# A change to a kernel

A Trainium2 kernel in Tile for eight cores. Each change is traced through the code before it is run; then its result is given, and at the end why.

## The inputs

From the reference program:

~~~python
D_MODEL = 2048
BATCH = 1
SEQ = 512
DEPTH = 2
HEAD_DIM = 128
H_FOX = 6
H_DSA = 6
H_MEM = 4
D_FOX = H_FOX * HEAD_DIM
D_DSA = H_DSA * HEAD_DIM
D_MEMG = H_MEM * HEAD_DIM
D_MIX = D_FOX + D_DSA + D_MEMG
IDX_HEADS = 16
IDX_DIM = 64
INDEX_TOPK = 256
N_MEM = 256
Q_BLOCK = 128
ROPE_THETA = 10000.0
LN_EPS = 1e-5
ALPHA = (2 * DEPTH) ** 0.25
BETA = (8 * DEPTH) ** -0.25
NEG = -1e30
SPLITS = (
    D_FOX, D_FOX, D_FOX, D_FOX, H_FOX,
    D_DSA, D_DSA, D_DSA, D_DSA,
    IDX_HEADS * IDX_DIM, IDX_DIM, IDX_HEADS,
    D_MEMG, D_MEMG,
)
N_IN = sum(SPLITS)
kernel_name = "hybrid_fox_dsa_memory_deepnorm"
_drawn_inputs = setup_float32
def setup_float32(seed: int = 0) -> dict:
    key = jax.random.key(0)
    ks = jax.random.split(key, 8)
    x = jax.random.normal(ks[0], (BATCH, SEQ, D_MODEL), jnp.float32)
    mem = jax.random.normal(ks[1], (BATCH, N_MEM, D_MODEL), jnp.float32)
    w_in = jax.random.normal(ks[2], (DEPTH, D_MODEL, N_IN), jnp.float32) * D_MODEL ** -0.5
    b_forget = 3.0 + 0.5 * jax.random.normal(ks[3], (DEPTH, H_FOX), jnp.float32)
    w_mem_kv = jax.random.normal(ks[4], (DEPTH, D_MODEL, 2 * D_MEMG), jnp.float32) * D_MODEL ** -0.5
    w_out = jax.random.normal(ks[5], (DEPTH, D_MIX, D_MODEL), jnp.float32) * (D_MIX ** -0.5) * BETA
    ln_gain = 1.0 + 0.05 * jax.random.normal(ks[6], (DEPTH, D_MODEL), jnp.float32)
    ln_bias = 0.02 * jax.random.normal(ks[7], (DEPTH, D_MODEL), jnp.float32)
    return {"x": x, "mem": mem, "w_in": w_in, "b_forget": b_forget, "w_mem_kv": w_mem_kv,
            "w_out": w_out, "ln_gain": ln_gain, "ln_bias": ln_bias}
def setup_float32(seed=0):
    import zlib
    import numpy as np
    out = dict(_drawn_inputs(seed))
    spreads = {}
    factors = {'mem': 3.724, 'b_forget': 22.944, 'w_mem_kv': 3.653}
    for name, (base, spread) in spreads.items():
        noise = np.random.default_rng([zlib.crc32(name.encode()), seed]).standard_normal(out[name].shape)
        drawn = base * np.exp(spread * noise) if base else spread * noise
        out[name] = __import__('jax').numpy.asarray(drawn.astype(out[name].dtype))
    for name, factor in factors.items():
        out[name] = (out[name] * factor).astype(out[name].dtype)
    return out
def setup_inputs():
    return {k: jnp.asarray(v).astype(jnp.bfloat16) for k, v in setup_float32(0).items()}
~~~

## The kernel

This version passes the check below.

~~~python
import numpy as np
import ml_dtypes
import concourse.bass as bass
import concourse.tile as tile
from concourse import mybir
BF = mybir.dt.bfloat16
F32 = mybir.dt.float32
ALU = mybir.AluOpType
ACTF = mybir.ActivationFunctionType
AX = mybir.AxisListType
G8 = [list(range(8))]
NEG = -1e30
ALPHA = float((2 * 2) ** 0.25)
EPS = 1e-5
QSCALE = float(128 ** -0.5)
NK = (256, 256, 384, 512)
MSPAN = ((0, 256), (128, 256), (256, 384), (256, 512))
MOFF = (0, 256, 384, 512)
def input_shard_spec():
    return {}
def _tables():
    def tab(half):
        inv = (np.float32(10000.0) ** (-np.arange(half, dtype=np.float32) / np.float32(half))).astype(np.float32)
        ang = np.arange(512, dtype=np.float32)[:, None] * inv[None, :]
        c, s = np.cos(ang).T, np.sin(ang).T
        return np.concatenate([c, c], 0), np.concatenate([s, s], 0)
    c128, s128 = tab(64)
    c64, s64 = tab(32)
    c64, s64 = np.concatenate([c64, c64], 0), np.concatenate([s64, s64], 0)
    pos = np.arange(512)
    caus = np.where(pos[:, None] >= pos[None, :], 0.0, NEG).astype(np.float32)
    per = np.zeros((8, 128, 2432), np.float32)
    own = np.zeros((8, 128, 130), np.float32)
    for r in range(8):
        dsa = 3 <= r < 6
        per[r, :, 256:768] = c128 if dsa else 1.0
        per[r, :, 768:1280] = s128 if dsa else 0.0
        m = np.zeros((128, 4, 512), np.float32)
        if r < 6:
            m[:] = caus.reshape(4, 128, 512).transpose(1, 0, 2)
        else:
            m[:, :, 256:] = NEG
        if r < 3:
            for t in range(2):
                for part in range(3):
                    per[r, 32 * part + 2 * r + t, 2048 + t * 128:2048 + t * 128 + 128] = -1.0
        if dsa:
            per[r, :, 2304:2432] = np.eye(128, dtype=np.float32)
        for b, (m0, m1) in enumerate(MSPAN):
            per[r, :, 1280 + MOFF[b]:1280 + MOFF[b] + m1 - m0] = m[:, b, m0:m1]
        rows = (128 * np.arange(4)[:, None] + 16 * r + np.arange(16)[None, :]).reshape(-1)
        for kh in range(2):
            per[r, 64 * kh:64 * kh + 64, 0:256] = caus[rows, 256 * kh:256 * kh + 256]
        own[r, :, 0:64], own[r, :, 64:128] = c64[:, rows], s64[:, rows]
        own[r, :, 128], own[r, :, 129] = not dsa, QSCALE * (not dsa)
    bf = ml_dtypes.bfloat16
    return per.reshape(1024, -1).astype(bf), own.reshape(1024, 130)
def _consts():
    rm = np.zeros((128, 128), np.float32)
    r64 = np.zeros((128, 128), np.float32)
    for m in range(64):
        rm[m + 64, m] = -1.0
        rm[m, m + 64] = 1.0
    for b in (0, 64):
        for m in range(32):
            r64[b + m + 32, b + m] = -1.0
            r64[b + m, b + m + 32] = 1.0
    e = np.tile(np.eye(64, dtype=np.float32), (2, 1))
    i1 = np.eye(128, dtype=np.float32)
    hi = np.float32(ml_dtypes.bfloat16(1.0 / QSCALE))
    return np.concatenate([i1, rm, r64, -i1, -hi * i1, -(np.float32(1.0 / QSCALE) - hi) * i1, e], 1).astype(ml_dtypes.bfloat16)
def kernel(tc, ins, outs):
    nc = tc.nc
    x, mem, w_in = ins["x"], ins["mem"], ins["w_in"]
    b_f, w_mem, w_out = ins["b_forget"], ins["w_mem_kv"], ins["w_out"]
    ln_g, ln_b = ins["ln_gain"], ins["ln_bias"]
    out = outs[0]
    per_np, own_np = _tables()
    cst_d = nc.inline_tensor(_consts(), name="cst")
    per_d = nc.inline_tensor(per_np, name="per")
    otab_d = nc.inline_tensor(own_np, name="otab")
    pid = nc.sync.partition_id()
    col_off = nc.sync.snap(256 * pid)
    iq_off = nc.sync.snap(6150 + 128 * pid)
    pid128 = nc.sync.snap(128 * pid)
    ge3 = (pid + 5) // 8
    ge6 = (pid + 2) // 8
    q_off = nc.sync.snap(256 * pid + 2310 * ge3 + 3408 * ge6)
    g_off = nc.sync.snap(2304 + 256 * pid + 2310 * ge3 + 1616 * ge6)
    k_off = nc.sync.snap(768 + 256 * pid + 2310 * ge3)
    m_off = nc.sync.snap(256 * (pid % 2))
    pid32 = nc.sync.snap(32 * pid)
    pe_pid = nc.tensor.partition_id()
    dv_row = nc.vector.snap(16 * nc.vector.partition_id())
    pe_x = nc.tensor.snap(((pe_pid + 2) // 8) * 4096)
    with (
        tc.sbuf_pool(name="cst", bufs=1) as cp,
        tc.sbuf_pool(name="wts", bufs=1) as wp,
        tc.sbuf_pool(name="act", bufs=1) as ap,
        tc.sbuf_pool(name="wk2", bufs=2) as wk,
        tc.sbuf_pool(name="wk3", bufs=5) as wk3,
        tc.psum_pool(name="pmm", bufs=3) as pmm,
        tc.psum_pool(name="pss", bufs=2) as pss,
        tc.psum_pool(name="ppt", bufs=2) as ppt,
        tc.psum_pool(name="pms", bufs=1) as pms,
    ):
        dma = nc.sync.dma_start
        def put(cc, dsts, srcs, pat="R p f -> S p R f", sizes=None):
            sems = [T["free"].pop(0) for _ in dsts] if cc is T.get("cc") else cc.sems
            inc = [cc.remote_dma_broadcast_einops(d, s, remote_sem=q, repeat=pat, sizes=sizes) for q, d, s in zip(sems, dsts, srcs)]
            for q, n, d in zip(sems, inc, dsts):
                cc.wait_inc(q, n, acquire=[d])
        def gather(dsts, srcs, pat="R p f -> S p R f", sizes=None):
            with tc.collective(replica_groups=G8, shared_outs=list(dsts), sems=len(dsts)) as cc:
                put(cc, dsts, srcs, pat, sizes)
        def alltoall(dst, src):
            with tc.collective(replica_groups=G8, shared_outs=[dst[:]], sems=1) as cc:
                (rs,) = cc.sems
                inc = cc.remote_dma_broadcast_einops(dst[:], src[:], remote_sem=rs, rearrange="R p S f -> S p R f")
                cc.wait_inc(rs, inc, acquire=[dst[:]])
        def gated(ins_, on):
            if on is not None:
                tc.add_manual_dep(ins_.ins, on.ins.name, mybir.DependencyInfo(mybir.DependencyClass.Sync, mybir.DependencyReason.DATA), reason="dma order")
        vw = lambda a: a.rearrange("(t p) n -> p t n", p=128)
        def load(W, nm, l, on=None):
            wi = w_in[l]
            if nm == "sm":
                t = W[nm] = wp.tile([128, 16, 102], BF, name=f"wsm{l}")
                nc.gpsimd.memset(t[:, :, 80:96], 0.0)
                gated(dma(out=t[:, :, 0:80], in_=vw(w_in[l, :, 7174:7254])), on)
                gated(dma(out=t[:, :, 96:102], in_=vw(w_in[l, :, 3072:3078])), on)
            elif nm == "iq":
                t = W[nm] = wp.tile([128, 16, 128], BF, name=f"wiq{l}")
                gated(dma(out=t[:], in_=vw(w_in[l, :, bass.ds(iq_off, 128)])), on)
            elif nm == "o":
                t = W[nm] = wp.tile([128, 16, 256], BF, name="wo")
                gated(dma(out=t[:], in_=vw(w_out[l, :, bass.ds(col_off, 256)])), on)
            elif nm in "qg":
                t = W[nm] = wp.tile([128, 16, 256], BF, name=f"w{nm}{l}")
                gated(dma(out=t[:], in_=vw(w_in[l, :, bass.ds(q_off if nm == "q" else g_off, 256)])), on)
        def load_kv(W, l, on=None, what="kv"):
            for nm in what:
                W[nm] = wp.tile([128, 16, 256], BF, name=f"w{nm}")
            with tc.If(pid < 6) as cmp:
                for nm in what:
                    d = nm == "v"
                    gated(dma(out=W[nm][:], in_=vw(w_in[l, :, bass.ds(k_off + 768 * d, 256)])), on)
            with cmp.Else():
                for nm in what:
                    d = nm == "v"
                    gated(dma(out=W[nm][:], in_=vw(w_mem[l, :, bass.ds(m_off + 512 * d, 256)])), on)
        cst = cp.tile([128, 832], BF, name="cstt")
        dma(out=cst[:, 0:128], in_=cst_d[:, 0:128])
        xr = cp.tile([128, 4, 256], BF, name="xr")
        xv = x[0, :, bass.ds(col_off, 256)].rearrange("(b p) c -> p b c", p=128)
        for hf in range(2):
            dma(out=xr[:, 2 * hf:2 * hf + 2, :], in_=xv[:, 2 * hf:2 * hf + 2, :])
        ident, rm, r64, nident = (cst[:, i * 128:i * 128 + 128] for i in range(4))
        isq, e2 = cst[:, 512:768], cst[:, 768:832]
        WS = [{}, {}]
        bfc = cp.tile([128, 2], BF, name="bfc")
        otab = cp.tile([128, 130], F32, name="otabt")
        lof = otab[:, 128:130]
        mrow = cp.tile([32, 2048], BF, name="mrow")
        pcs = cp.tile([128, 1280], BF, name="pcs")
        cau2, cost, sint = pcs[:, 0:256], pcs[:, 256:768], pcs[:, 768:1280]
        per = cp.tile([128, 1152], BF, name="pert")
        flg = per[:, 1024:1152]
        gbc = cp.tile([128, 2, 2], BF, name="gbc")
        gbf = cp.tile([128, 2, 2], F32, name="gbf")
        gbr = cp.tile([128, 2, 256], BF, name="gbr")
        def ln_consts(on):
            for i, src in enumerate((ln_g, ln_b)):
                gated(dma(out=gbc[:, i, :], in_=src[0, bass.ds(col_off, 256)].rearrange("(j p) -> p j", p=128)), on)
                gated(dma(out=gbr[:, i, :], in_=src[1:2, bass.ds(col_off, 256)].to_broadcast([128, 256])), on)
        XM = [cp.tile([128, 2, 16, 256], BF, name=f"XM{hf}") for hf in range(2)]
        XF = [t[:].rearrange("p s t f -> p (s t f)") for t in XM]
        nc.gpsimd.memset(XM[1][:, 1], 0.0)
        bff = cp.tile([128, 2], F32, name="bff")
        ones6 = cp.tile([128, 1], F32, name="ones6")
        nc.vector.memset(ones6[:], 1.0)
        mhalf = cp.tile([128, 2], F32, name="mhalf")
        nc.vector.memset(mhalf[:], -0.5)
        qbd = cp.tile([128, 8, 128], BF, name="qbd")
        nc.vector.memset(qbd[:], 0.0)
        csp = cp.tile([128, 512], BF, name="csp")
        nc.vector.memset(csp[:], 0.0)
        smo = cp.tile([128, 64], F32, name="smo")
        nc.vector.memset(smo[:], 0.0)
        T = {}
        ORD = [(j, r) for j in range(2) for r in range(8)]
        fr = slice(64, 70)
        def spread(l, hf, xn):
            pt = [ppt.tile([128, 256], BF, name="xTps", tag="pt") for j in range(2)]
            xo = T["xo", l, hf] = ap.tile([128, 2, 256], BF, name=f"xo{l}{hf}")
            for j in range(2):
                for b in range(2):
                    mm = nc.tensor.transpose(pt[j][:, b * 128:b * 128 + 128], xn[:, b, j * 128:j * 128 + 128], ident)
                if l and j == 0:
                    nc.scalar.activation(out=xo[:, j, :], in_=pt[j][:], func=ACTF.Identity, scale=gbf[:, 0, j:j + 1], bias=gbf[:, 1, j:j + 1])
                elif l:
                    nc.vector.tensor_scalar(out=xo[:, j, :], in0=pt[j][:], scalar1=gbf[:, 0, j:j + 1], scalar2=gbf[:, 1, j:j + 1],
                                            op0=ALU.mult, op1=ALU.add)
                elif j == 0:
                    nc.scalar.copy(xo[:, j, :], pt[j][:])
                else:
                    nc.vector.tensor_copy(xo[:, j, :], pt[j][:])
            return mm
        def send(l, hfs):
            gather([XM[hf][:, 0, j * 8:j * 8 + 8, :] for hf in hfs for j in range(2)], [T["xo", l, hf][:, j, :] for hf in hfs for j in range(2)])
        def mem_T():
            ps = ppt.tile([128, 16, 32], BF, name="mTps", tag="pt")
            for j in range(2):
                for r in range(8):
                    mm = nc.tensor.transpose(ps[:, j * 8 + r, :], mrow[:, (2 * r + j) * 128:(2 * r + j) * 128 + 128], ident[0:32, 0:32])
            mo = ap.tile([128, 16, 32], BF, name="mTo", tag="xo10")
            nc.vector.tensor_copy(mo[:], ps[:])
            return mo, mm
        def mem_send(mo):
            gather([XM[0][:, 1, j * 8:j * 8 + 8, :].rearrange("p t (r f) -> p t r f", f=32) for j in range(2)],
                   [mo[:, j * 8:j * 8 + 8, :] for j in range(2)], "R p t f -> S p t R f")
        def small(l):
            W = WS[l]
            xw = ap.tile([128, 16, 64], BF, name="xw")
            pk = pss.tile([128, 512], F32, name="pk", tag="s")
            wsm = W["sm"]
            for hf in range(2):
                for j in range(2):
                    nc.vector.tensor_copy(xw[:, j * 8:j * 8 + 8, hf * 32:hf * 32 + 32].rearrange("p t (b q) -> p t b q", b=2),
                                          XM[hf][:, 0, j * 8:j * 8 + 8, :].rearrange("p t (b q) -> p t b q", b=2)[:, :, :, bass.ds(dv_row, 16)])
            for n, (j, r) in enumerate(ORD):
                xs = xw[:, j * 8 + r, :]
                mm = nc.tensor.matmul(pk[0:102, 0:64], wsm[:, 2 * r + j, :], xs, start=n == 0, stop=n == 15, skip_group_check=True)
            ikb = ap.tile([64, 64], BF, name="ikb")
            nc.scalar.copy(ikb[:], pk[0:64, 0:64])
            iwb = ap.tile([128, 64], BF, name="iwb")
            nc.scalar.copy(iwb[64:80, :], pk[64:80, 0:64])
            pk2 = pss.tile([128, 512], F32, name="pk2", tag="s")
            nc.tensor.matmul(pk2[0:64, 128:192], r64[0:64, 0:64], ikb[:], start=True, stop=True, skip_group_check=True)
            nc.tensor.matmul(pk2[0:64, 64:80], iwb[64:80, :], ident[64:80, 64:80], start=True, stop=True, skip_group_check=True)
            ika = ap.tile([64, 64], F32, name="ika")
            nc.vector.tensor_tensor(ika[:], pk[0:64, 0:64], otab[0:64, 0:64], op=ALU.mult)
            ikc = ap.tile([64, 64], F32, name="ikc")
            nc.vector.tensor_tensor(ikc[:], pk2[0:64, 128:192], otab[0:64, 64:128], op=ALU.mult)
            nc.vector.tensor_tensor(smo[0:64, :], ika[:], ikc[:], op=ALU.add)
            f6 = slice(96, 102)
            if l == 0:
                gated(nc.vector.tensor_copy(bff[96:102, :], bfc[96:102, :]), mm)
            zf = ap.tile([128, 64], F32, name="zf")
            nc.vector.tensor_scalar(out=zf[f6], in0=pk[f6, 0:64], scalar1=bff[f6, l:l + 1], scalar2=None, op0=ALU.add)
            za = ap.tile([128, 64], F32, name="za")
            nc.scalar.activation(out=za[f6], in_=zf[f6], func=ACTF.Abs)
            nc.scalar.activation(out=za[f6], in_=za[f6], func=ACTF.Exp, scale=-1.0)
            nc.scalar.activation(out=za[f6], in_=za[f6], func=ACTF.Ln, bias=1.0)
            nc.vector.scalar_tensor_tensor(out=smo[fr, :], in0=zf[f6], scalar=0.0, in1=za[f6], op0=ALU.min, op1=ALU.subtract)
            sma = T["sma", l] = ap.tile([128, 8, 64], F32, name="sma")
            gather([sma[:]], [smo[:]])
            wsl = ap.tile([128, 8], F32, name="wsl")
            iwv = pk2[0:64, 64:80].rearrange("p (j t) -> p t j", t=2)
            for t in range(2):
                nc.vector.tensor_copy(wsl[t * 64:t * 64 + 64, :], iwv[:, t])
            wd = T["wd", l] = ap.tile([128, 8, 64], BF, name="wd")
            nc.vector.tensor_tensor(wd[:], e2.unsqueeze(1).to_broadcast([128, 8, 64]), wsl[:].unsqueeze(2).to_broadcast([128, 8, 64]), op=ALU.mult)
        def small_q(l):
            W = WS[l]
            pi = pss.tile([128, 512], F32, name="pi", tag="s")
            for hf in range(2):
                for n, (j, r) in enumerate(ORD):
                    mm = nc.tensor.matmul(pi[:, hf * 256:hf * 256 + 256], W["iq"][:, 2 * r + j, :], XM[hf][:, 0, j * 8 + r, :],
                                          start=hf == 0 and n == 0, stop=n == 15, skip_group_check=True)
            iqs = ap.tile([128, 8, 4, 16], BF, name="iqs")
            nc.scalar.copy(iqs[:], pi[:].rearrange("p (h s f) -> p s h f", h=4, s=8))
            iqr = T["iqr", l] = ap.tile([128, 8, 64], BF, name="iqr")
            alltoall(iqr, iqs[:].rearrange("p s h f -> p s (h f)"))
        def index(l):
            iqr, sma, wd = (T[n, l] for n in ("iqr", "sma", "wd"))
            pri = pss.tile([128, 512], F32, name="prq", tag="s")
            nc.tensor.matmul(pri[:], r64, iqr[:].rearrange("p s f -> p (s f)"), start=True, stop=True)
            c_, s_ = (otab[:, o:o + 64].unsqueeze(1).to_broadcast([128, 8, 64]) for o in (0, 64))
            ia = ap.tile([128, 8, 64], F32, name="ia", tag="ft0")
            nc.vector.tensor_tensor(ia[:], iqr[:], c_, op=ALU.mult)
            ic = ap.tile([128, 8, 64], F32, name="ic", tag="ft1")
            nc.vector.tensor_tensor(ic[:], pri[:].rearrange("p (s f) -> p s f", s=8), s_, op=ALU.mult)
            for t in range(2):
                sl = slice(t * 64, t * 64 + 64)
                nc.vector.tensor_tensor(qbd[sl, :, sl], ia[sl], ic[sl], op=ALU.add)
            ki = ap.tile([128, 4, 8, 16], BF, name="ki")
            kiv = sma[0:64].rearrange("p r (h f) -> p h r f", h=4)
            nc.vector.tensor_copy(ki[0:64], kiv)
            nc.scalar.copy(ki[64:128], kiv)
            kif = ki[:].rearrange("p h r f -> p (h r f)")
            psc = pms.tile([128, 512], F32, name="psc", tag="ms")
            for j in range(8):
                p = (ppt if j % 2 else pss).tile([128, 512], F32, name="pix", tag="pt" if j % 2 else "s")
                nc.tensor.matmul(p[:], qbd[:, j, :], kif, start=True, stop=True)
                rl = wk.tile([128, 512], BF, name="rl")
                if j % 2 == 0:
                    nc.scalar.activation(out=rl[:], in_=p[:], func=ACTF.Relu)
                else:
                    nc.vector.tensor_scalar(out=rl[:], in0=p[:], scalar1=0.0, scalar2=None, op0=ALU.max)
                for kh in range(2):
                    nc.tensor.matmul(psc[kh * 64:kh * 64 + 64, 0:256], wd[:, j, :], rl[:, kh * 256:kh * 256 + 256],
                                     start=j == 0, stop=j == 7, skip_group_check=True)
            sco = T["sco", l] = ap.tile([128, 256], F32, name="sco")
            nc.vector.tensor_tensor(sco[:], psc[:, 0:256], cau2, op=ALU.add)
        def topk(l):
            sco = T["sco", l]
            srt = ap.tile([128, 128], F32, name="srt")
            wrk = ap.tile([128, 256], F32, name="wrk")
            for it in range(16):
                nc.vector.max(out=srt[:, it * 8:it * 8 + 8], in_=sco[:] if it == 0 else wrk[:])
                if it < 15:
                    nc.vector.match_replace(out=wrk[:], in_to_replace=srt[:, it * 8:it * 8 + 8],
                                            in_values=sco[:] if it == 0 else wrk[:], imm_value=-3e38)
            oth = ap.tile([64, 128], F32, name="oth")
            nc.vector.tensor_copy(oth[:], srt[64:128, :])
            mx = ap.tile([64, 128], F32, name="mx")
            nc.vector.tensor_tensor(mx[:], srt[0:64, :], oth[:, ::-1], op=ALU.max)
            thr = ap.tile([128, 1], F32, name="thr")
            thm = ap.tile([64, 1], F32, name="thm")
            nc.vector.tensor_reduce(out=thm[:], in_=mx[:], axis=AX.X, op=ALU.min)
            for kh in range(2):
                nc.vector.tensor_scalar(out=thr[kh * 64:kh * 64 + 64, :], in0=thm[:], scalar1=-1e29, scalar2=None, op0=ALU.max)
            mb = ap.tile([128, 256], BF, name="mb")
            nc.vector.tensor_scalar(out=mb[:], in0=sco[:], scalar1=thr[:], scalar2=NEG, op0=ALU.is_lt, op1=ALU.mult)
            msk = T["msk", l] = ap.tile([128, 8, 256], BF, name="msk")
            gather([msk[:]], [mb[:]], "R (g p) k -> S (R p) g k", sizes={"p": 16})
        def decay(l):
            lf = wk.tile([128, 4, 8, 16], F32, name="lf", tag="fc")
            nc.scalar.copy(lf[fr], T["sma", l][fr].rearrange("p r (h f) -> p h r f", h=4))
            cum = wk.tile([128, 512], F32, name="cum", tag="fa")
            nc.vector.tensor_tensor_scan(out=cum[fr], data0=ones6[fr].to_broadcast([6, 512]), data1=lf[fr].rearrange("p h r f -> p (h r f)"),
                                         initial=0.0, op0=ALU.mult, op1=ALU.add)
            nc.scalar.copy(csp[fr, :], cum[fr])
            res = wk.tile([128, 512], F32, name="res", tag="fc")
            nc.vector.tensor_tensor(res[fr], cum[fr], csp[fr, :], op=ALU.subtract)
            mdb = ap.tile([128, 512], BF, name="mdb")
            nc.scalar.copy(mdb[fr], res[fr])
            nc.scalar.copy(csp[0:6, :], mdb[fr])
            nc.vector.tensor_tensor(res[fr], res[fr], mdb[fr], op=ALU.subtract)
            nc.scalar.copy(csp[32:38, :], res[fr])
        def proj(l, hf, what):
            W = WS[l]
            X = XM[hf]
            tb = lambda t: t[:, 256 * hf:256 * hf + 256].unsqueeze(1).to_broadcast([128, 2, 256])
            v2 = lambda t: t.rearrange("p (h f) -> p h f", h=2)
            def mms(nm, own):
                p = pmm.tile([128, 512], F32, name=f"p{nm}", tag="mm")
                for h in range(2):
                    for n, (j, r) in enumerate(ORD):
                        c = (j * 8 + r) * 256
                        rhs = X[:, 0, j * 8 + r, :] if own else XF[hf][:, c:c + 4352][:, bass.ds(pe_x, 256)]
                        mm = nc.tensor.matmul(p[:, h * 256:h * 256 + 256], W[nm][:, 2 * r + j, h * 128:h * 128 + 128], rhs,
                                              start=h == 0 and n == 0, stop=n == 15, skip_group_check=True)
                        if h == 0 and n == 8:
                            T["on", l, hf, nm] = mm
                        if nm == "g" and hf and (h, n) == ((0, 8), (1, 0))[l]:
                            gated(mm, T["mk", l])
                        if nm == "q" and l and not hf and (h, n) == (1, 12):
                            gated(mm, T["xt", 1])
                return p, mm
            if what == 'q':
                qT = T["q", l, hf] = ap.tile([128, 2, 512], BF, name=f"qT{hf}")
                p, mm = mms("q", True)
                qb = wk.tile([128, 512], BF, name="qb")
                nc.scalar.mul(qb[:], p[:], QSCALE)
                pr_ = pmm.tile([128, 512], F32, name="pqr", tag="mm")
                nc.tensor.matmul(pr_[:], rm, qb[:], start=True, stop=True)
                rb = wk.tile([128, 512], BF, name="rb")
                nc.scalar.copy(rb[:], pr_[:])
                qa = wk.tile([128, 512], BF, name="qa", tag="ba")
                eng = nc.gpsimd if hf else nc.vector
                eng.tensor_tensor(v2(qa[:]), v2(qb[:]), tb(cost), op=ALU.mult)
                eng.tensor_tensor(v2(rb[:]), v2(rb[:]), tb(sint), op=ALU.mult)
                eng.tensor_tensor(qT[:, 0, :], qa[:], rb[:], op=ALU.add)
                for i in range(2):
                    nc.tensor.matmul(p[:], isq[:, i * 128:i * 128 + 128], qb[:], start=False, stop=i == 1, skip_group_check=True)
                nc.scalar.activation(out=qT[:, 1, :], in_=p[:], func=ACTF.Copy, scale=lof[:, 1:2])
            if what == 'g':
                gs = T["g", l, hf] = ap.tile([128, 512], BF, name=f"gs{hf}")
                p, mm = mms("g", True)
                th = wk.tile([128, 512], F32, name="th", tag="fa")
                nc.scalar.activation(out=th[:], in_=p[:], func=ACTF.Tanh, scale=0.5)
                if hf:
                    gf = p
                else:
                    gf = wk.tile([128, 512], F32, name="gf", tag="fc")
                    nc.scalar.copy(gf[:], p[:])
                nc.vector.scalar_tensor_tensor(out=gs[:], in0=th[:], scalar=1.0, in1=gf[:], op0=ALU.add, op1=ALU.mult)
            if what == 'k':
                kT = T["k", l, hf] = ap.tile([128, 512], BF, name=f"kT{hf}")
                p, mm = mms("k", False)
                if l and hf == 0:
                    load(W, "o", l, mm)
                kb = wk.tile([128, 512], BF, name="kb", tag="qb")
                nc.scalar.copy(kb[:], p[:])
                pr_ = pmm.tile([128, 512], F32, name="pkr", tag="mm")
                nc.tensor.matmul(pr_[:], rm, kb[:], start=True, stop=True)
                rb = wk.tile([128, 512], BF, name="rb")
                nc.scalar.copy(rb[:], pr_[:])
                ka = wk.tile([128, 512], BF, name="ka", tag="ba")
                nc.gpsimd.tensor_tensor(v2(ka[:]), v2(kb[:]), tb(cost), op=ALU.mult)
                nc.gpsimd.tensor_tensor(v2(rb[:]), v2(rb[:]), tb(sint), op=ALU.mult)
                nc.gpsimd.tensor_tensor(kT[:], ka[:], rb[:], op=ALU.add)
                if hf == 0:
                    kL = T["kl", l] = ap.tile([128, 512], BF, name="kL")
                    nc.tensor.matmul(p[:], nident, kb[:], start=False, stop=True, skip_group_check=True)
                    nc.scalar.activation(out=kL[:], in_=p[:], func=ACTF.Copy, scale=lof[:, 0:1])
            if what == 'v':
                V = T["v", l, hf] = ap.tile([128, 2, 256], BF, name=f"V{hf}")
                p, mm = mms("v", False)
                vb = wk.tile([128, 512], BF, name="vb", tag="qb")
                nc.scalar.copy(vb[:], p[:])
                pvt = ppt.tile([128, 2, 256], BF, name="pvt", tag="pt")
                for h in range(2):
                    for st in range(2):
                        nc.tensor.transpose(pvt[:, st, h * 128:h * 128 + 128], vb[:, h * 256 + st * 128:h * 256 + st * 128 + 128], ident)
                nc.scalar.copy(V[:], pvt[:])
        def attend(l, hf):
            qT, gs, msk, kL = T["q", l, hf], T["g", l, hf], T["msk", l], T["kl", l]
            yT = ap.tile([128, 512], BF, name=f"yT{hf}")
            for bb in range(2):
                b = 2 * hf + bb
                nk = NK[b]
                nkt = nk // 128
                for h in range(2):
                    rows = slice(h * 256 + bb * 128, h * 256 + bb * 128 + 128)
                    h2 = slice(h * 256, h * 256 + 256)
                    S = (pmm if h else pss).tile([128, 512], F32, name="S", tag="mm" if h else "s")
                    def acc(sl, a, k, first=False, last=False):
                        return nc.tensor.matmul(S[sl], a, k, start=first, stop=last, skip_group_check=True)
                    full = slice(None)
                    acc((full, slice(0, nk)), per[:, 768 + h * 128:896 + h * 128], csp[:, 0:nk], first=True)
                    m0, m1 = MSPAN[b]
                    acc((full, slice(m0, m1)), ident, per[:, MOFF[b]:MOFF[b] + m1 - m0])
                    acc((full, slice(0, 256)), qT[:, 0, rows], T["k", l, 0][:, h2])
                    acc((full, slice(0, 256)), qT[:, 1, rows], T["k", l, 0][:, h2])
                    acc((full, slice(0, 256)), qT[:, 0, rows], kL[:, h2])
                    if hf:
                        acc((full, slice(256, nk)), qT[:, 0, rows], T["k", l, 1][:, h * 256:h * 256 + nk - 256])
                    for kh in range(1 + hf):
                        n = min(256, (b + 1) * 128 - kh * 256)
                        mk = acc((full, slice(kh * 256, kh * 256 + n)), flg, msk[:, kh * 4 + b, 0:n], last=True)
                    if b == 1 and h == 1:
                        T["mk", l] = mk
                    if l == 0 and b == 0 and h == 0:
                        load(WS[1], "g", 1, mk)
                    nm = wk3.tile([128, 1], F32, name="nm")
                    nc.vector.tensor_reduce(out=nm[:], in_=S[:, 0:nk], axis=AX.X, op=ALU.max, negate=True)
                    P = wk3.tile([128, 512], BF, name="P")
                    sm = wk3.tile([128, 1], F32, name="sm")
                    nc.scalar.activation(out=P[:, 0:nk], in_=S[:, 0:nk], func=ACTF.Exp, bias=nm[:], accum_out=sm[:])
                    ri = wk3.tile([128, 1], F32, name="ri")
                    nc.vector.reciprocal(ri[:], sm[:])
                    D = wk3.tile([128, 128], BF, name="D")
                    nc.vector.tensor_scalar(out=D[:], in0=ident, scalar1=ri[:], scalar2=0.5 / ALPHA, op0=ALU.mult, op1=ALU.mult)
                    PT = ppt.tile([128, 4, 128], F32, name="PT", tag="pt")
                    for kt in range(nkt):
                        nc.tensor.matmul(PT[:, kt, :], P[:, kt * 128:kt * 128 + 128], D[:], start=True, stop=True)
                    PTs = wk3.tile([128, 4, 128], BF, name="PTs")
                    nc.scalar.copy(PTs[:, 0:nkt], PT[:, 0:nkt])
                    for kt in range(nkt):
                        nc.tensor.matmul(PT[:, 0, :], T["v", l, kt // 2][:, kt % 2, h * 128:h * 128 + 128], PTs[:, kt, :],
                                         start=kt == 0, stop=kt == nkt - 1, skip_group_check=True)
                    nc.vector.tensor_tensor(yT[:, rows], PT[:, 0, :], gs[:, rows], op=ALU.mult)
            yall = T["y", l, hf] = ap.tile([128, 8, 512], BF, name=f"yall{hf}")
            if hf == 0:
                gather([yall[:]], [yT[:]])
            T["yT", hf] = yT
        def outp(l, hf):
            W, yall, xo = WS[l], T["y", l, hf], T["xo", l, hf]
            z = (pms if hf else pmm).tile([128, 512], F32, name="z", tag="ms" if hf else "mm")
            zb = [z[:, b * 256:b * 256 + 256] for b in range(2)]
            for b in range(2):
                for j in range(2):
                    nc.tensor.matmul(zb[b][:, j * 128:j * 128 + 128], xo[:, j, b * 128:b * 128 + 128], ident,
                                     start=b == 0 and j == 0, stop=False, skip_group_check=True)
            T["z", l, hf] = zb
            for b in range(2):
                for h in range(2):
                    for r in range(8):
                        o = h * 256 + b * 128
                        mm = nc.tensor.matmul(zb[b], yall[:, r, o:o + 128], W["o"][:, 2 * r + h, :],
                                              start=False, stop=h == 1 and r == 7, skip_group_check=True)
                        if hf and l == 0 and b and h == 0 and r == 0:
                            gated(mm, T["xt", 0])
            T["zm"] = mm
        def stats(l, hf, on=None):
            zb = T["z", l, hf]
            st = ap.tile([128, 12], F32, name=f"st{hf}")
            for b in range(2):
                gated(nc.vector.bn_stats(out=st[:, b * 6:b * 6 + 6], in_=zb[b]), on)
            put(T["cc"], [T["sta", l, hf][:]], [st[:]])
        def norm(l, hf):
            zb, sta = T["z", l, hf], T["sta", l, hf]
            mv = ap.tile([128, 2, 2], F32, name=f"mv{hf}")
            for b in range(2):
                agg = nc.vector.bn_aggr(out=mv[:, b, :], in_=sta[:, :, b * 6:b * 6 + 6])
            var = ap.tile([128, 2], F32, name=f"var{hf}")
            nc.vector.tensor_scalar(out=var[:], in0=mv[:, :, 1], scalar1=EPS / (ALPHA * ALPHA), scalar2=None, op0=ALU.add)
            rs = ap.tile([128, 2], F32, name=f"rs{hf}")
            nc.gpsimd.tensor_tensor(rs[:], var[:], mhalf[:], op=ALU.pow)
            if l == 0:
                nmr = ap.tile([128, 2], F32, name=f"nmr{hf}")
                nc.vector.scalar_tensor_tensor(out=nmr[:], in0=mv[:, :, 0], scalar=-1.0, in1=rs[:], op0=ALU.mult, op1=ALU.mult)
                xn = T["xn", hf] = ap.tile([128, 2, 256], BF, name=f"xn{hf}")
                nc.vector.tensor_scalar(out=xn[:, 1, :], in0=zb[1], scalar1=mv[:, 1, 0:1], scalar2=rs[:, 1:2], op0=ALU.subtract, op1=ALU.mult)
                nc.scalar.activation(out=xn[:, 0, :], in_=zb[0], func=ACTF.Identity, scale=rs[:, 0:1], bias=nmr[:, 0:1])
                return
            fin = T["fin", hf]
            fo = ap.tile([128, 2, 256], BF, name=f"fo{hf}", tag=f"xn{hf}")
            t = ap.tile([128, 2, 256], F32, name=f"ft{hf}", tag=f"ft{hf}")
            for b in range(2):
                nc.vector.scalar_tensor_tensor(out=t[:, b, :], in0=zb[b], scalar=mv[:, b, 0:1], in1=gbr[:, 0, :], op0=ALU.subtract, op1=ALU.mult)
            for b in range(2):
                nc.vector.scalar_tensor_tensor(out=fo[:, b, :], in0=t[:, b, :], scalar=rs[:, b:b + 1], in1=gbr[:, 1, :], op0=ALU.mult, op1=ALU.add)
            put(T["cc"], [fin[:, b] for b in range(2)], [fo[:, b, :] for b in range(2)])
        def store(hf, on=None):
            for b in range(2):
                r0 = (2 * hf + b) * 128
                gated(nc.sync.dma_start(out=out[0, r0:r0 + 128, :], in_=T["fin", hf][:, b].rearrange("p r c -> p (r c)")), on if b else None)
        with tc.block(schedule_with_timeline_sim=True):
            load(WS[0], "q", 0)
            spread(0, 0, xr[:, 0:2, :])
            mm = spread(0, 1, xr[:, 2:4, :])
            send(0, (0, 1))
            gated(dma(out=mrow[:], in_=mem[0, bass.ds(pid32, 32), :]), mm)
            gated(dma(out=cst[:, 128:832], in_=cst_d[:, 128:832]), mm)
            load(WS[0], "iq", 0, mm)
            load(WS[0], "sm", 0, mm)
            gated(dma(out=bfc[96:102, :], in_=b_f.rearrange("l h -> h l")), mm)
            gated(dma(out=otab[:], in_=otab_d[bass.ds(pid128, 128), :]), mm)
            gated(dma(out=pcs[:], in_=per_d[bass.ds(pid128, 128), 0:1280]), mm)
            proj(0, 0, "q")
            mo, mm = mem_T()
            load(WS[0], "g", 0, mm)
            for l in range(2):
                if l == 0:
                    small_q(l)
                    small(l)
                    mem_send(mo)
                    proj(0, 1, "q")
                else:
                    small(l)
                    small_q(l)
                    proj(l, 0, "q")
                    load_kv(WS[1], 1, T["on", 1, 0, "q"], "k")
                    proj(l, 0, "g")
                    load_kv(WS[1], 1, T["on", 1, 0, "g"], "v")
                index(l)
                topk(l)
                if l == 0:
                    proj(l, 0, "g")
                    on = T["on", 0, 0, "g"]
                    load_kv(WS[0], 0, on)
                    gated(dma(out=per[:], in_=per_d[bass.ds(pid128, 128), 1280:2432]), on)
                    load(WS[0], "o", 0, on)
                    for nm in ("sm", "iq", "q"):
                        load(WS[1], nm, 1, on)
                    ln_consts(on)
                decay(l)
                for w, hf in (("k", 0), ("v", 0)) if l == 0 else (("k", 0), ("v", 0), ("q", 1)):
                    proj(l, hf, w)
                for w in "kv":
                    proj(l, 1, w)
                attend(l, 0)
                proj(l, 1, "g")
                attend(l, 1)
                for hf in range(2):
                    T["sta", l, hf] = ap.tile([128, 8, 12], F32, name=f"sta{hf}")
                    if l:
                        T["fin", hf] = wp.tile([128, 2, 8, 256], BF, name=f"fin{hf}", tag=("wq0", "wg0")[hf])
                y1 = T["y", l, 1]
                if l == 0:
                    nxt = [[XM[hf][:, 0, j * 8:j * 8 + 8, :] for j in range(2)] for hf in range(2)]
                else:
                    nxt = [[T["fin", hf][:, b] for b in range(2)] for hf in range(2)]
                with tc.collective(replica_groups=G8, shared_outs=[y1[:], T["sta", l, 0][:], T["sta", l, 1][:], *nxt[0], *nxt[1]], sems=7) as cc:
                    T["cc"], T["free"] = cc, list(cc.sems)
                    put(cc, [y1[:]], [T["yT", 1][:]])
                    outp(l, 0)
                    stats(l, 0)
                    if l == 0:
                        gated(nc.vector.tensor_copy(gbf[:], gbc[:]), T["mk", 0])
                    norm(l, 0)
                    if l == 0:
                        T["xt", 0] = spread(1, 0, T["xn", 0])
                        put(cc, nxt[0], [T["xo", 1, 0][:, j, :] for j in range(2)])
                    outp(l, 1)
                    stats(l, 1)
                    if l:
                        store(0, T["zm"])
                    norm(l, 1)
                    if l == 0:
                        T["xt", 1] = spread(1, 1, T["xn", 1])
                        put(cc, nxt[1], [T["xo", 1, 1][:, j, :] for j in range(2)])
                    T["cc"] = None
                if l:
                    store(1)
~~~

## The check

Each version is built for the chip and then run in the instruction-level simulator with its race detector on. The run must end, and the outputs must be finite and agree with the reference within bounds. A version can fail by a data race, a semaphore race, a deadlock, NaN or inf, wrong values, a read of memory that it has not written, or a refusal by the build. The simulator fills memory that was never written with NaN and refuses most reads of bytes that still belong to an earlier tile. Tile gives a tile its slot at its first write; tiles of one tag take their slots in the order in which the code first writes them, while other ready work may be reordered; a deadlock over slots is found when the kernel is built. The race detector takes semaphore waits and drains, with what follows from them, as order. Queue order serves between TensorE's matmuls and transposes, except in the row-tile case below; on another engine it does not order a compute instruction's write after an earlier compute instruction's read, whatever the distance. It also counts as data races, when nothing orders them, two engines on one PSUM bank and 32-partition quadrant, reads included; two matmuls from different row tiles of one tiling mode into one bank and quadrant; and two Pool instructions in which different Q7 cores both read or both write the same 16 partitions, the cores being counted from each operand's start partition. A wait on an engine's compute instruction covers its earlier compute instructions. Most reads of SBUF or PSUM bytes last written under another tensor's name are refused, padding included.

## Change 1, to the kernel above

~~~diff
--- before.py
+++ after.py
@@ -3,6 +3,7 @@
 import concourse.bass as bass
 import concourse.tile as tile
 from concourse import mybir
+from concourse.replica_groups import get_cc_xor_peer_info
 BF = mybir.dt.bfloat16
 F32 = mybir.dt.float32
 ALU = mybir.AluOpType
@@ -508,17 +509,57 @@
                 nc.scalar.activation(out=xn[:, 0, :], in_=zb[0], func=ACTF.Identity, scale=rs[:, 0:1], bias=nmr[:, 0:1])
                 return
             fin = T["fin", hf]
-            fo = ap.tile([128, 2, 256], BF, name=f"fo{hf}", tag=f"xn{hf}")
+            fo = fin[:, 0]
             t = ap.tile([128, 2, 256], F32, name=f"ft{hf}", tag=f"ft{hf}")
             for b in range(2):
                 nc.vector.scalar_tensor_tensor(out=t[:, b, :], in0=zb[b], scalar=mv[:, b, 0:1], in1=gbr[:, 0, :], op0=ALU.subtract, op1=ALU.mult)
             for b in range(2):
                 nc.vector.scalar_tensor_tensor(out=fo[:, b, :], in0=t[:, b, :], scalar=rs[:, b:b + 1], in1=gbr[:, 1, :], op0=ALU.mult, op1=ALU.add)
-            put(T["cc"], [fin[:, b] for b in range(2)], [fo[:, b, :] for b in range(2)])
+            cc, sem = T["cc"], T["free"].pop(0)
+            for arm in tc.SwitchCoreId([mybir.EngineType.Pool], n=128):
+                r = arm.logical % 8
+                if r:
+                    to = get_cc_xor_peer_info(arm.logical, r)
+                    cc.remote_dma(fin[:, r], fin[:, 0], remote_sem=sem, pid=to.peer_pid, routing_id=to.peer_routing_id, dma_engine_mask=to.peer_dma_mask)
+                else:
+                    inc = sum(bin(get_cc_xor_peer_info(arm.logical + q, q).peer_dma_mask).count("1") for q in range(1, 8))
+                    cc.wait_inc(sem, inc, acquire=[fin[:]])
         def store(hf, on=None):
             for b in range(2):
                 r0 = (2 * hf + b) * 128
-                gated(nc.sync.dma_start(out=out[0, r0:r0 + 128, :], in_=T["fin", hf][:, b].rearrange("p r c -> p (r c)")), on if b else None)
+                gated(nc.sync.dma_start(out=out[0, r0:r0 + 128, :].rearrange("p (r c) -> p r c", r=8), in_=T["fin", hf][:, :, b, :]), on if b else None)
+        def finish(l):
+            for hf in range(2):
+                T["sta", l, hf] = ap.tile([128, 8, 12], F32, name=f"sta{hf}")
+                if l:
+                    T["fin", hf] = wp.tile([128, 8, 2, 256], BF, name=f"fin{hf}", tag=("wq0", "wg0")[hf])
+            y1 = T["y", l, 1]
+            if l == 0:
+                nxt = [[XM[hf][:, 0, j * 8:j * 8 + 8, :] for j in range(2)] for hf in range(2)]
+            else:
+                nxt = [[T["fin", hf][:]] for hf in range(2)]
+            with tc.collective(replica_groups=G8, shared_outs=[y1[:], T["sta", l, 0][:], T["sta", l, 1][:], *nxt[0], *nxt[1]], sems=3 + len(nxt[0]) * 2) as cc:
+                T["cc"], T["free"] = cc, list(cc.sems)
+                put(cc, [y1[:]], [T["yT", 1][:]])
+                outp(l, 0)
+                stats(l, 0)
+                if l == 0:
+                    gated(nc.vector.tensor_copy(gbf[:], gbc[:]), T["mk", 0])
+                norm(l, 0)
+                if l == 0:
+                    T["xt", 0] = spread(1, 0, T["xn", 0])
+                    put(cc, nxt[0], [T["xo", 1, 0][:, j, :] for j in range(2)])
+                outp(l, 1)
+                stats(l, 1)
+                if l:
+                    store(0, T["zm"])
+                norm(l, 1)
+                if l == 0:
+                    T["xt", 1] = spread(1, 1, T["xn", 1])
+                    put(cc, nxt[1], [T["xo", 1, 1][:, j, :] for j in range(2)])
+                T["cc"] = None
+            if l:
+                store(1)
         with tc.block(schedule_with_timeline_sim=True):
             load(WS[0], "q", 0)
             spread(0, 0, xr[:, 0:2, :])
@@ -566,34 +607,6 @@
                 attend(l, 0)
                 proj(l, 1, "g")
                 attend(l, 1)
-                for hf in range(2):
-                    T["sta", l, hf] = ap.tile([128, 8, 12], F32, name=f"sta{hf}")
-                    if l:
-                        T["fin", hf] = wp.tile([128, 2, 8, 256], BF, name=f"fin{hf}", tag=("wq0", "wg0")[hf])
-                y1 = T["y", l, 1]
                 if l == 0:
-                    nxt = [[XM[hf][:, 0, j * 8:j * 8 + 8, :] for j in range(2)] for hf in range(2)]
-                else:
-                    nxt = [[T["fin", hf][:, b] for b in range(2)] for hf in range(2)]
-                with tc.collective(replica_groups=G8, shared_outs=[y1[:], T["sta", l, 0][:], T["sta", l, 1][:], *nxt[0], *nxt[1]], sems=7) as cc:
-                    T["cc"], T["free"] = cc, list(cc.sems)
-                    put(cc, [y1[:]], [T["yT", 1][:]])
-                    outp(l, 0)
-                    stats(l, 0)
-                    if l == 0:
-                        gated(nc.vector.tensor_copy(gbf[:], gbc[:]), T["mk", 0])
-                    norm(l, 0)
-                    if l == 0:
-                        T["xt", 0] = spread(1, 0, T["xn", 0])
-                        put(cc, nxt[0], [T["xo", 1, 0][:, j, :] for j in range(2)])
-                    outp(l, 1)
-                    stats(l, 1)
-                    if l:
-                        store(0, T["zm"])
-                    norm(l, 1)
-                    if l == 0:
-                        T["xt", 1] = spread(1, 1, T["xn", 1])
-                        put(cc, nxt[1], [T["xo", 1, 1][:, j, :] for j in range(2)])
-                    T["cc"] = None
-                if l:
-                    store(1)
+                    finish(0)
+        finish(1)
~~~

### Trace

**1. The diff, hunk by hunk.**
- Import of `get_cc_xor_peer_info`.
- `norm`, layer 1: `fo` becomes `fin[:, 0]` instead of its own tile under tag `xn{hf}`. Two broadcast `put`s are replaced by a `SwitchCoreId` on Pool with n=128, holding either a `remote_dma` or a `wait_inc` on one semaphore.
- `store`: the source becomes `fin[:, :, b, :]` and the destination is viewed as `p r c`.
- `finish(l)`: the tail moves into a function. `fin` goes from [128,2,8,256] to [128,8,2,256], still under tags `wq0`/`wg0`. The semaphore count becomes `3 + len(nxt[0]) * 2`.
- Loop: the tail is removed. `finish(0)` is called when l is 0, and `finish(1)` after the loop.

**2. The move into `finish`.** Is anything lost or reordered? The loop ends with l=1, so `finish(1)` follows `attend(1, 1)` exactly as the old body did. `y1`, `nxt`, the `put`s, `outp`, `stats`, `norm`, `spread` and `store` keep their order. The names used are in scope: the parameter, locals, entries of `T`, and names of the kernel function and the module. The move keeps the order of the code, but `finish(1)` now stands outside the `tc.block`, where the old layer 1 tail stood inside it.

**3. Semaphore count.** For l=0, `nxt[0]` has two entries, giving 3+4 = 7. The pops are y1 (1), two `stats` (2), and two `put`s of two (4), which makes 7. For l=1, `nxt[0]` has one entry, giving 3+2 = 5. The pops are y1 (1), `stats` (2), and one in each `norm` (2), which makes 5. The counts agree.

**4. Space and shapes.** The old `fin` holds 2·8·256·2 = 8192 bytes per partition. The new one holds 8·2·256·2 = 8192. The `wq0` and `wg0` weights are 16·256·2 = 8192. The slots are unchanged. `fin[:, 0]` is [128,2,256], so `fo[:, b, :]` is [128,256], matching `t[:, b, :]` and `gbr[:, 1, :]`. VectorE writes bf16 to SBUF, which is allowed. `out[0, r0:r0+128, :]` split with r=8 gives [128,8,256], the same as `fin[:, :, b, :]`. Both put the partitions in dim 0.

**5. Who sends to whom?** Each core runs only the arm matching its own id. For ids 0..7, r = id % 8.
- Core 0: r = 0. It sends nothing, sums the engine-mask bit counts for q = 1..7, and waits with `acquire=[fin[:]]`.
- Core 1: r = 1. Its peer is 1 xor 1 = 0, and it writes `fin[:, 0]` into core 0's `fin[:, 1]`.
- Core 4: its peer is 4 xor 4 = 0, and it fills core 0's slot 4.
- Core 7: its peer is 7 xor 7 = 0, and it fills core 0's slot 7.

So this is a gather onto core 0, not an all-to-all exchange. The suspicion of an XOR permutation of the columns is answered for core 0: slot r holds core r's columns 256r..256r+255, and slot 0 holds its own. `store` places slot r at those columns.

**6. The wait on core 0.** Core 0 evaluates peer info for `arm.logical + q` with q, the same arguments that the senders q use. The sum therefore covers the seven masks used by the seven sends. Whether one mask bit means exactly one increment is inside `remote_dma`, which is not printed; no fault is drawn from it. The Trainium skill's page on DMA says that data has landed only once the full increment has arrived. This wait asks for the full total.

**7. Can a peer write core 0's `fin` too early?** `fin` is listed in `shared_outs` for the collective, as before. The ready handshake for those tiles is not printed here. The destination slots 1..7 are disjoint from each other and from slot 0, which only core 0's VectorE writes.

**8. Source of a send.** `fin[:, 0]` is written by the two `scalar_tensor_tensor` calls and then read by `remote_dma` under the same tensor name. Tile sees that read after write. The `store` also reads `fin[:, 0]`; these two DMA reads of SBUF beside each other are harmless.

**9. Cores 1 to 7 after their arm.** Who writes their `fin[:, 1:8]`? In layer 1 the local writes to `fin` are only `fo[:, b, :]`, which is slot 0. Remote writes go only to core 0, by step 5. In the old version every core received all eight blocks through the broadcast `put`. Those two puts, and the `acquire` of each `fin[:, b]` on every core, have been removed, and `wait_inc` now runs only in the r = 0 arm.

**10. Is the read confined to core 0?** `store` is called unconditionally, as `store(0, T["zm"])` and `store(1)`. It contains no `tc.If` and no use of `pid`. For each b it issues a DMA from `fin[:, :, b, :]`, all eight slots. On core 1, slot 0 was written by its own `fo`, and slots 1..7 by nothing under the name `fin0`. Those bytes last held `wq0`, the layer 0 query weights loaded by `load(WS[0], "q", 0)`. For hf=1 they held `wg0`. The check refuses most reads of bytes that still belong to an earlier tile.

**11. Could something mark those bytes written?** `shared_outs` names the tile as a target of remote writes, but naming a target moves no data. `acquire=[fin[:]]` stands only in core 0's arm. No memset of `fin` exists, whereas `XM[1][:, 1]` gets one because nothing fills it before `proj` reads it. If the bookkeeping did treat the slot as taken over, cores 1..7 would still store old weights in seven of eight column blocks, plus their own columns at block 0. Only a comparison limited to core 0 would then be satisfied, and the printed text does not state such a limit.

**12. PSUM and order.** In layer 1 the `zb` reads remain VectorE, as before. Dropping the separate `fo` tile removes one use of tag `xn{hf}`. No new bank pair appears.

**13. Weighing.** Core 0's path looks consistent in slots, counts and columns. The fault met first is on cores 1..7: the unconditional `store(0, ...)` should read slots 1..7 of `fin0`, which no instruction or peer wrote there and which still carry the weight tile's bytes. This depends on no schedule. Wrong output on those cores would rank next. A pass would need only core 0's read and output to count. The forecast is a refused read of another tile's bytes.

Verdict before the run: it reads memory that it has not written, or goes out of bounds (chance of passing: 27 in 100).

### Result

The version read memory that it had not written, or went out of bounds.

~~~text
concourse.bass_interp.WorkerFailure: Worker process crashed during simulation: 2 (exit code 1), 4 (exit code 1), 5 (exit code 1), 6 (exit code 1), 7 (exit code 1)
Worker 2 raised RuntimeError: Attempt to read data for sbuf tensor fin0_1959 (id: 286) accessed memory that's potentially conflicting with
- wq0_155 (line 140, id: 24)
(The other workers' errors are in this exception's `raised`, and on stderr.)
~~~

## Trying a fix

Steps 9 and 10 found this fault: worker 2 reads `fin0_1959` where `wq0_155` still stands, because its unconditional `store(0, T["zm"])` takes slots that only core 0 receives. The repair keeps the gather and lets only core 0 store; `store(1)` over `wg0` has the same slip.

~~~diff
--- before.py
+++ after.py
@@ -526,7 +526,8 @@
                     cc.wait_inc(sem, inc, acquire=[fin[:]])
         def store(hf, on=None):
-            for b in range(2):
-                r0 = (2 * hf + b) * 128
-                gated(nc.sync.dma_start(out=out[0, r0:r0 + 128, :].rearrange("p (r c) -> p r c", r=8), in_=T["fin", hf][:, :, b, :]), on if b else None)
+            with tc.If(pid < 1):
+                for b in range(2):
+                    r0 = (2 * hf + b) * 128
+                    gated(nc.sync.dma_start(out=out[0, r0:r0 + 128, :].rearrange("p (r c) -> p r c", r=8), in_=T["fin", hf][:, :, b, :]), on if b else None)
         def finish(l):
             for hf in range(2):
~~~

Only core 0 now reads `fin`, and there slots 1 to 7 are filled by its peers before the announced count lets the stores run. `load_kv` already gates DMAs inside a `tc.If` on `pid`, so the form should build. The main risk is a comparison of every core's output, since cores 1 to 7 no longer write theirs; a branch inside the open collective and the mask-bit total are smaller ones. Chance of passing: 66 in 100.

The patched version passed the check.

The run confirms that the branch builds inside the open collective and that the check accepts a result stored by core 0 alone; the patched version was not run on a chip. The patch cures the fault: the unfilled slots are no longer read, and the gather stays. It gives up a stored result on cores 1 to 7. The sentence above that only core 0 now reads `fin` is too wide: cores 1 to 7 still read slot 0, which their own VectorE wrote, as the source of their `remote_dma`. Both calls of `store` are covered, and the printed code shows no further place to mend.

## Why change 1 failed

The deciding rule, a refusal to read bytes that still belong to an earlier tile, comes from the check and the message. Before the change, the broadcast `put(T["cc"], [fin[:, b] for b in range(2)], ...)` filled all eight blocks of `fin` on every core, and its acquired waits held the stores, so an unconditional `store` was sound.

On a chip (not run) the failing version would, by the code, store stale weights into seven of eight column blocks of `out` on cores 1 to 7; core 0's copy would be complete.

The trace in hindsight. The trace's forecast was right, and steps 9 and 10 decided it. Recounted: seven semaphores for layer 0, five for layer 1, 8192 bytes for either `fin` shape. Step 6 left open whether one mask bit is one increment, and step 7 the ready handshake; the patched version keeps both lines and passes in the simulator, which shows no fault there but says nothing of a chip. Step 9's clause that `wait_inc` now runs only in the r = 0 arm is wrong in its wording: the call executes nothing and only announces a count for the acquired buffer. A read after the join waits for the largest count of any arm, and the join pads the other arms up to it, so cores 1 to 7 lacked the data and not a wait. Step 11's doubt about bookkeeping is settled by the message: the earlier owner was still recorded. Its condition for a pass, that only core 0's output counts, fits the patched version's pass, in which only core 0 stores. Cores 2 and 7 are absent from the listed workers, though they run the same `store`; the printed text does not say why.

To carry over. When a broadcast becomes a gather onto one core, check every later read of the destination on the cores that no longer receive, here the unconditional `store`, and which tile last owned those bytes.
